# A change to a kernel

A Trainium2 kernel in Tile. Each change is traced through the code before it is run; then its result is given, and at the end why.

## The inputs

From the reference program:

~~~python
D_MODEL = 1024
BATCH = 1
SEQ = 128
DEPTH = 2
DEC_BATCH = 1
DEC_SEQ = 256
PAST_LEN = 128
GRID_W = 64
D_FF = 2816
S5_WIDTH = 512
S5_GROUP = 16
S5_GROUPS = S5_WIDTH // S5_GROUP
S5_STATE = 64
CONV_WIDTH = 256
CONV_K = 31
SG_WIDTH = 256
SG_CHUNK = 128
SG_HEADS = 4
SG_HEAD_DIM = SG_WIDTH // SG_HEADS
N_BRANCH = 3
IN_COLS = S5_WIDTH + 2 * CONV_WIDTH + 2 * SG_WIDTH
N_MOD = 9
EPS = 1e-6
kernel_name = 'hybrid_s5_conv_sgmlp_diffusion_step'
_first_inputs = setup_inputs
_narrow_inputs = setup_inputs
~~~

The reference program's inputs, by name, type and shape:

~~~text
x_prompt: float32 [1, 128, 1024]
x_sample: float32 [1, 256, 1024]
state_ssm: float32 [1, 2, 2, 32, 64, 2]
c: float32 [1, 1024]
c_ctx: float32 [1024]
w_mod: float32 [2, 1024, 9216]
b_mod: float32 [2, 9216]
norm_g: float32 [2, 3, 1024]
ffn_w1: float32 [2, 2, 1024, 5632]
ffn_w2: float32 [2, 2, 2816, 1024]
w_in: float32 [2, 1024, 1536]
w_gate: float32 [2, 1024, 3072]
b_gate: float32 [2, 3072]
s5_a_re: float32 [2, 2, 32, 64]
s5_a_im: float32 [2, 2, 32, 64]
s5_log_dt: float32 [2, 2, 32]
s5_b_re: float32 [2, 2, 32, 64, 16]
s5_b_im: float32 [2, 2, 32, 64, 16]
s5_c_re: float32 [2, 2, 32, 16, 64]
s5_c_im: float32 [2, 2, 32, 16, 64]
s5_d: float32 [2, 512]
s5_w_glu: float32 [2, 512, 512]
w_br_a: float32 [2, 512, 1024]
conv_w: float32 [2, 31, 256]
conv_b: float32 [2, 256]
conv_ln_g: float32 [2, 256]
conv_ln_b: float32 [2, 256]
w_br_b: float32 [2, 256, 1024]
sg_ln_g: float32 [2, 256]
sg_ln_b: float32 [2, 256]
sg_w: float32 [2, 4, 128, 128]
sg_b: float32 [2, 4, 128]
w_br_c: float32 [2, 256, 1024]
w_out: float32 [2, 1024, 1024]
final_g: float32 [1024]
~~~

## The kernel

This version passes the check below. Parts that the changes do not touch are left out, as marked.

~~~python
import math
from collections import deque
from functools import partial
from contextlib import ExitStack, nullcontext
import concourse.bass as bass
import concourse.tile as tile
from concourse import mybir
from concourse._compat import with_exitstack
from concourse.masks import make_identity
F32 = mybir.dt.float32
F32R = mybir.dt.float32r
I32 = mybir.dt.int32
AF = mybir.ActivationFunctionType
ALU = mybir.AluOpType
PSUM = bass.MemoryType.PSUM
DRAM = bass.MemoryType.DRAM
P = 128
DEPTH = 2
D = 1024
KD = D // P
NCTX = 128
NLAT = 256
NT = NCTX + NLAT
NX = NT + 2
SEGS = ((0, 0, NCTX), (1, NCTX, NT))
GRID_W = 64
DFF = 2816
FT = DFF // P
CHUNKS = ((0, 8), (8, 16), (16, 22))
NMOD = 9
EPS = 1e-6
G = 32
H = 16
PS = 64
TC = 8
CC = NCTX // TC
CL = NLAT // TC
NCH = CC + CL
EC = CC + 1
EL = CL + 1
NE = EC + EL
CONV_K = 31
PADW = CONV_K // 2
CW = NT + 3 * PADW
CO = CW - 2 * PADW
WU = 1024
MG = 2048
TWO_PI = 2.0 * math.pi
GELU_A = 0.044715
GELU_S = 2.0 * math.sqrt(2.0 / math.pi)
@with_exitstack
def hybrid_step(ctx: ExitStack, tc: tile.TileContext, I, pos_r, pos_c, y_prompt, y_sample, new_state):
# ... lines 53 to 55 left out
    cst = ctx.enter_context(tc.tile_pool(name="cst", bufs=1))
    wrp = ctx.enter_context(tc.tile_pool(name="wrp", bufs=3))
    whp = ctx.enter_context(tc.tile_pool(name="whp", bufs=3))
    hp = ctx.enter_context(tc.tile_pool(name="hp", bufs=1))
    ap_ = ctx.enter_context(tc.tile_pool(name="ap", bufs=9))
    tp = ctx.enter_context(tc.tile_pool(name="tp", bufs=2))
    mx = ctx.enter_context(tc.tile_pool(name="mx", bufs=1))
    sp = ctx.enter_context(tc.tile_pool(name="sp", bufs=1))
    ps_mm = ctx.enter_context(tc.tile_pool(name="ps_mm", bufs=4, space=PSUM))
    ps_ax = ctx.enter_context(tc.tile_pool(name="ps_ax", bufs=2, space=PSUM))
    ps_tb = ctx.enter_context(tc.tile_pool(name="ps_tb", bufs=2, space=PSUM))
    drm = ctx.enter_context(tc.tile_pool(name="drm", bufs=1, space=DRAM))
    def mm_bank():
        return ps_mm.tile([P, 512], F32, tag="mm", name="mm")
    def ax_bank():
        return ps_ax.tile([P, 512], F32, tag="ax", name="ax")
    def tb_bank():
        return ps_tb.tile([P, 512], F32, tag="tb", name="tb")
    def tmp(name, n=NT):
        if n <= 16:
            return tp.tile([P, n], F32, tag="tiny", name=name, bufs=8)
        return tp.tile([P, n], F32, tag="t", name=name, bufs=8)
    def c4(shape, name):
        return sp.tile(shape, F32, tag="c4", name=name, bufs=5)
    def c3(shape, name):
        return sp.tile(shape, F32, tag="c3", name=name, bufs=5)
    def c2(shape, name):
        return sp.tile(shape, F32, tag="c2", name=name, bufs=7)
    def m6(shape, name, dt=F32):
        return mx.tile(shape, dt, tag="m6", name=name, bufs=4)
    def s1(shape, name):
        return sp.tile(shape, F32, tag="s1", name=name, bufs=7)
    def tt(out, a, b, op, eng=None):
        (eng or dve).tensor_tensor(out, a, b, op=op)
    def mul(out, a, b, eng=None):
        tt(out, a, b, ALU.mult, eng)
    def add(out, a, b, eng=None):
        tt(out, a, b, ALU.add, eng)
    def sub(out, a, b, eng=None):
        tt(out, a, b, ALU.subtract, eng)
    def ts_(out, a, s1, s2=None, op0=ALU.mult, op1=None):
        if s2 is None:
            dve.tensor_scalar(out, a, s1, None, op0=op0)
        else:
            dve.tensor_scalar(out, a, s1, s2, op0=op0, op1=op1)
    def stt(out, a, s, b, op0=ALU.mult, op1=ALU.add):
        dve.scalar_tensor_tensor(out, a, s, b, op0=op0, op1=op1)
    def split(full, hi, lo):
        act.activation(hi, full, AF.Copy)
        sub(lo, full, hi.bitcast(F32))
    ident = cst.tile([P, P], F32, tag="ident", name="ident")
    make_identity(nc, ident)
    ones = cst.tile([P, P], F32, tag="ones", name="ones")
    pool.memset(ones, 1.0)
    eps_t = cst.tile([P, 1], F32, tag="eps", name="eps_t")
    pool.memset(eps_t, EPS)
    def transpose(out, in_, rows):
        pe.transpose(out, in_, ident[:rows, :rows])
    early = {"on": True}
    def ahead():
        return nullcontext() if early["on"] else tc.high_priority()
    def wraw(src, kt, ncol):
        raw = wrp.tile([P, WU], F32, tag="wr", name="wr")
        with ahead():
            nc.sync.dma_start(
                raw[:, : kt * ncol].rearrange("p (k c) -> p k c", c=ncol),
                src.rearrange("(k p) c -> p k c", p=P),
            )
        return raw
    def emit_unit(src, later=None):
        kt, ncol = src.shape[0] // P, src.shape[1]
        raw = wraw(src, kt, ncol)
        n = kt * ncol
        hi = whp.tile([P, WU], F32R, tag="wh", name="wh")
        lo = whp.tile([P, WU], F32R, tag="wl", name="wl")
        if later is None:
            with (ahead() if early["on"] else tc.high_priority(10)):
                split(raw[:, :n], hi[:, :n], lo[:, :n])
        else:
            act.activation(hi[:, :n], raw[:, :n], AF.Copy)
            for a in (slice(0, ncol), slice(ncol, n)):
                later.append(partial(sub, lo[:, a], raw[:, a], hi[:, a].bitcast(F32)))
        return (
            hi[:, :n].rearrange("p (k c) -> p k c", c=ncol),
            lo[:, :n].rearrange("p (k c) -> p k c", c=ncol),
        )
    LOOK = 2
# ... lines 143 to 145 left out
    def prefetch(i):
        while len(ready) <= min(i, len(seq) - 1):
            ready.append(emit_unit(seq[len(ready)]))
    def next_unit(src):
        i = state["i"]
        state["i"] = i + 1
        assert str(seq[i]) == str(src), (i, seq[i], src)
        prefetch(i + LOOK)
        u = ready[i]
        ready[i] = None
        return u
    def proj_srcs(srcs):
        n = srcs[0].shape[0] // P
        return [s[k0 * P : k1 * P, :] for k0, k1 in kparts(n) for s in srcs]
    def mm3(out, w, x, k, cols, first, last):
        wh, wl = w
        xh, xl = x
        pe.matmul(out, wh[:, k, cols], xh, start=first, stop=False)
        pe.matmul(out, wh[:, k, cols], xl, start=False, stop=False)
        pe.matmul(out, wl[:, k, cols], xh, start=False, stop=last)
        for _ in range(3):
            if small:
                small.popleft()()
    small = deque()
    def flush():
        while small:
            small.popleft()()
    def mcols(m):
        return slice(m * P, (m + 1) * P)
    tracks = []
    def track(gen, rate, start=0):
        tracks.append([gen, rate, -start * rate])
    def tick():
        flush()
        for t in list(tracks):
            t[2] += t[1]
            while t[2] >= 1.0:
                t[2] -= 1.0
                try:
                    next(t[0])
                except StopIteration:
                    tracks.remove(t)
                    break
    def drain():
        for t in tracks:
            for _ in t[0]:
                pass
        tracks.clear()
    def kparts(n):
        return [(k, min(k + 4, n)) for k in range(0, n, 4)]
    def proj(srcs, xs, nt=NT, kfirst=False, between=None):
        n = srcs[0].shape[0] // P
        out = [(mm_bank(), mm_bank()) for _ in srcs]
        for k0, k1 in kparts(n):
            for s, o in zip(srcs, out):
# ... lines 201 to 209 left out
                tick()
        return out if len(srcs) > 1 else out[0]
    x = [cst.tile([P, NT], F32, tag=f"x{k}", name=f"x{k}") for k in range(KD)]
    tok = {}
    def load_tokens():
        posr = tmp("posr", 4 * (NLAT // GRID_W)).rearrange("p (k r) -> p k r", k=4)
        posc = tmp("posc", 4 * GRID_W).rearrange("p (k c) -> p k c", k=4)
        raws = []
        for t in range(3):
            raw = c4([P, D], "xraw")
            src = I["x_prompt"][0] if t == 0 else I["x_sample"][0, (t - 1) * P : t * P, :]
            nc.sync.dma_start(raw, src)
            raws.append(raw)
        nc.scalar.dma_start(posr, pos_r)
        nc.scalar.dma_start(posc, pos_c)
        tok["x"] = raws, posr, posc
# ... lines 226 to 241 left out
    def vector_rows(l, q):
        rows = tmp("rows", P)
        rows2 = tmp("rowsb", P)[:76, :]
        q.dma_start(rows2[0:72, :], I["b_mod"][l].rearrange("(k p) -> k p", p=P))
# ... lines 246 to 257 left out
        ):
            src = (I[nm] if nm == "final_g" else I[nm][l]).rearrange(pat, p=P)
            q.dma_start(rows[r0 : r0 + src.shape[0], :], src)
            r0 += src.shape[0]
        return rows, rows2
    def load_vectors(l, rows, rows2):
        b = ax_bank()
        transpose(b[:, :P], rows, P)
        pv = cst.tile([P, P], F32, tag=f"pv{l}", name=f"pv{l}")
        act.activation(pv, b[:, :P], AF.Copy)
        pv_t.append(pv)
        b = ax_bank()
        transpose(b[:, :76], rows2, 76)
        bm = cst.tile([P, 76], F32, tag=f"bm{l}", name=f"bm{l}")
        act.activation(bm, b[:, :76], AF.Copy)
        bm_t.append(bm)
    def svec(l, i):
        return bm_t[l][:, 72 + i : 73 + i]
    silu_c = cst.tile([P, KD, 32], F32, tag="silu_c", name="silu_c")
    def cond_rows():
        pool.memset(silu_c, 0.0)
        crow = tmp("crow", P)[:16, :]
        nc.scalar.dma_start(crow[0:8, :], I["c_ctx"].rearrange("(k p) -> k p", p=P))
        nc.scalar.dma_start(crow[8:16, :], I["c"][0].rearrange("(k p) -> k p", p=P))
        return crow
    def load_cond(crow):
        b = ax_bank()
        transpose(b[:, :16], crow, 16)
        for s in range(2):
            act.activation(silu_c[:, :, s], b[:, 8 * s : 8 * s + 8], AF.Silu)
    mod_t = [cst.tile([P, 72, 2], F32, tag=f"mod{l}", name=f"mod{l}") for l in range(DEPTH)]
    sc_t = [[cst.tile([P, KD, 2], F32, tag=f"sc{l}{i}", name=f"sc{l}{i}") for i in range(3)] for l in range(DEPTH)]
    gt_t = [[cst.tile([P, KD, 2], F32, tag=f"gt{l}{i}", name=f"gt{l}{i}") for i in range(3)] for l in range(DEPTH)]
    def mod_group(l, q):
        half = isinstance(q, tuple)
        if half:
            c0 = q[1] * 512
            starts = [c0, c0 + 256, D + c0, D + c0 + 256]
            parts = [I["w_mod"][l][:, :MG].rearrange("r (a b c) -> r a b c", a=2, b=2)[:, :, q[1], :]]
        else:
            n = min(MG, NMOD * D - q * MG)
            starts = [q * MG + i * n // 4 for i in range(4)]
            parts = [I["w_mod"][l][:, q * MG + c : q * MG + c + WU] for c in range(0, n, WU)]
        w = WU * len(parts) // 4
        nb = w // P
        def load(k):
            raws = []
            for src in parts:
                raw = c4([P, WU], "modw") if half and k > 3 else m6([P, WU], "modw")
                dst = raw.rearrange("p (a c) -> p a c", a=2) if half else raw
                with ahead():
                    nc.sync.dma_start(dst, src[k * P : (k + 1) * P])
                raws.append(raw)
            return raws
        if half:
            loaded = [load(k) for k in range(KD)]
            yield
        b = ax_bank()
        for k in range(KD):
            raws = loaded[k] if half else load(k)
            for s in range(4):
                i, c = divmod(s * w, WU)
                pe.matmul(
                    b[32 * s : 32 * s + 32, :w],
                    silu_c[:, k, :],
                    raws[i][:, c : c + w],
                    start=(k == 0),
                    stop=(k == KD - 1),
                    skip_group_check=True,
                )
            yield
        ev = sp.tile([P, 512], F32, tag="c2", name="modev", bufs=7)
        act.activation(ev[:, :w], b[:, :w], AF.Copy)
        yield
        b2 = ax_bank()
        for j in range(nb):
            transpose(b2[:, j * P : (j + 1) * P], ev[:, j * P : (j + 1) * P], P)
        src = b2[:, :w].rearrange("p (b s r) -> p b s r", s=4, r=32)
        for s, c0 in enumerate(starts):
            j0 = c0 // P
            bias = bm_t[l][:, j0 : j0 + nb].unsqueeze(2).to_broadcast([P, nb, 2])
            add(mod_t[l][:, j0 : j0 + nb, :], src[:, :, s, 0:2], bias)
    pick = cst.tile([P, 2, 32], F32, tag="pick", name="pick")
    pool.memset(pick, 0.0)
    for s_ in range(2):
        pool.memset(pick[:, s_, s_ : s_ + 1], 1.0)
    def mod_wide(l, c0, n=WU):
        acc = [c4([P, WU], f"macc{s}") for s in range(2)]
        for k in range(KD):
            raw = m6([P, WU], "modw")
            nc.sync.dma_start(raw, I["w_mod"][l][k * P : (k + 1) * P, c0 : c0 + WU])
            for s in range(2):
                if k == 0:
                    act.activation(acc[s], raw, AF.Copy, scale=silu_c[:, k, s : s + 1])
                else:
                    stt(acc[s], raw, silu_c[:, k, s : s + 1], acc[s])
                yield
        w = WU // 4
        b = ax_bank()
        for s in range(4):
            for i in range(2):
                pe.matmul(
                    b[32 * s : 32 * s + 32, :w],
                    pick[:, i, :],
                    acc[i][:, s * w : (s + 1) * w],
                    start=(i == 0),
                    stop=(i == 1),
                    skip_group_check=True,
                )
        yield
        mod_out(l, b, [c0 + s * w for s in range(4)], w)
        yield
    def mod_out(l, b, starts, w):
        nb = w // P
        ev = sp.tile([P, 512], F32, tag="c2", name="modev", bufs=7)
        act.activation(ev[:, :w], b[:, :w], AF.Copy)
        b2 = ax_bank()
        for j in range(nb):
            transpose(b2[:, j * P : (j + 1) * P], ev[:, j * P : (j + 1) * P], P)
        src = b2[:, :w].rearrange("p (b s r) -> p b s r", s=4, r=32)
        for s, c0 in enumerate(starts):
            j0 = c0 // P
            bias = bm_t[l][:, j0 : j0 + nb].unsqueeze(2).to_broadcast([P, nb, 2])
            add(mod_t[l][:, j0 : j0 + nb, :], src[:, :, s, 0:2], bias)
    def mod_vec(l, i):
        return mod_t[l][:, 8 * i : 8 * i + 8, :]
    def norm_scale(l, i, k0=0, k1=KD):
        g = pv_t[l][:, 8 * i + k0 : 8 * i + k1].unsqueeze(2).to_broadcast([P, k1 - k0, 2])
        stt(sc_t[l][i][:, k0:k1, :], mod_vec(l, 3 * i + 1)[:, k0:k1, :], 1.0, g, op0=ALU.add, op1=ALU.mult)
    def gate_scale(l, i):
        ts_(gt_t[l][i], mod_vec(l, 3 * i + 2), 1.0 if i == 1 else 0.5)
    class Stats:
        def __init__(self):
            self.acc = None
            self.std = tmp("std", 4)
            self.loaded = False
        def on(self, m):
            sq = tmp("sq")
            act.activation(sq, x[m], AF.Square)
            if m == 0:
                self.acc = sq
            else:
                nacc = tmp("sqacc") if m == 1 else self.acc
                add(nacc, self.acc, sq)
                self.acc = nacc
            if m == 4 and not self.loaded:
                self.preload(sq)
        def preload(self, t):
            act.activation(self.std[:, 3:4], t[:, 0:1], AF.Sqrt, bias=eps_t)
            self.loaded = True
        def finish(self, b):
            cs = [slice(t * P, (t + 1) * P) for t in range(3)]
            for t in range(3):
                pe.matmul(b[:, t : t + 1], self.acc[:, cs[t]], ones[:, 0:1], start=True, stop=True)
            act.activation(self.std[:, :3], b[:, :3], AF.Sqrt, bias=eps_t, scale=1.0 / D)
            self.rstd = tmp("rstd", 4)
            dve.reciprocal(self.rstd, self.std)
    def diag_rows(cols):
        dg = tmp("diag")
        for t in range(3):
            ts_(dg[:, t * P : (t + 1) * P], ident, cols[:, t : t + 1])
        return dg
    def bcast_diag(dg):
        b = ax_bank()
        pe.matmul(b[:, :NT], ones, dg, start=True, stop=True)
        return b
    class Lead:
        def __init__(self, l, i):
            self.sh = mod_vec(l, 3 * i)
            self.sc = sc_t[l][i]
            self.st = Stats()
            self.xs = []
            self.hs = []
        def raw(self):
            k = len(self.xs)
            hi = ap_.tile([P, NX], F32R, tag="ah", name="xh")
            lo = ap_.tile([P, NX], F32R, tag="al", name="xl")
# ... lines 435 to 443 left out
        def steps(self):
# ... lines 445 to 452 left out
            for k in range(KD):
# ... lines 454 to 456 left out
                hi = hp.tile([P, NT], F32R, tag=f"hh{k}", name=f"hh{k}")
                lo = hp.tile([P, NT], F32R, tag=f"hl{k}", name=f"hl{k}")
# ... lines 459 to 468 left out
        def start(self):
            track(self.steps(), 1.0)
        def proj(self, src):
            return proj([src], self.xs, NX, True)
        def result(self, b):
            t = tmp("ld")
            s = tmp("lds", 2)
            with tc.high_priority():
                mul(t, b[:, :NT], self.rb)
                act.activation(s, b[:, NT:NX], AF.Copy)
            return t, s
    class First:
        def __init__(self):
            self.st = Stats()
            self.hs = []
        def root(self):
            self.st.finish(ax_bank())
            self.dg = diag_rows(self.st.rstd)
        def bcast(self):
            self.rb = bcast_diag(self.dg)
            self.xr = []
        def scale(self, k0):
            for k in range(k0, k0 + 4):
                t = ap_.tile([P, NX], F32, tag="al", name="xr")[:, :NT]
                mul(t, self.rb[:, :NT], x[k])
                self.xr.append(t)
        def half(self, k0, lows=()):
            sh, sc = mod_vec(0, 0), sc_t[0][0]
            def low(k):
                hi, lo = self.hs[k]
                sub(lo, self.xr[k], hi.bitcast(F32))
            for k in range(k0, k0 + 4):
                t = self.xr[k]
                hi = hp.tile([P, NT], F32R, tag=f"hh{k}", name=f"hh{k}")
                lo = hp.tile([P, NT], F32R, tag=f"hl{k}", name=f"hl{k}")
# ... lines 504 to 507 left out
                if k > k0:
                    low(k - 1)
                if k - k0 < len(lows):
                    lows[k - k0]()
            low(k0 + 3)
    def residual(l, i, m, b):
        for s, a, e in SEGS:
            stt(x[m][:, a:e], b[:, a:e], gt_t[l][i][:, m, s : s + 1], x[m][:, a:e])
    def a_pair():
        hi = ap_.tile([P, NX], F32R, tag="ah", name="ah")
        lo = ap_.tile([P, NX], F32R, tag="al", name="al")
        return hi[:, :NT], lo[:, :NT]
    def ffn_srcs(l, j):
        w1 = I["ffn_w1"][l, j]
        w2 = I["ffn_w2"][l, j]
        for c0, c1 in CHUNKS:
            for f in range(c0, c1, 2):
                gu = [w1[:, f * P : (f + 2) * P], w1[:, DFF + f * P : DFF + (f + 2) * P]]
                if f == 0 and (l, j) == (0, 0):
                    yield from proj_srcs(gu)
                else:
                    for s in gu:
                        yield from proj_srcs([s])
            for n in range(4):
                yield from proj_srcs([w2[c0 * P : c1 * P, n * 2 * P : (n + 1) * 2 * P]])
    def ffn(l, j, i, ld, nxt, more=None):
        w1 = I["ffn_w1"][l, j]
        w2 = I["ffn_w2"][l, j]
        lead = 0 if more else 4
        if lead:
            ld.start()
        for ci, (c0, c1) in enumerate(CHUNKS):
            acts = []
            for f in range(c0, c1, 2):
                gu = [w1[:, f * P : (f + 2) * P], w1[:, DFF + f * P : DFF + (f + 2) * P]]
                sg = []
                av = []
                if f == 0 and more:
                    bg, bu = proj(gu, ld.hs, NT, True, more)
                else:
                    bg = ld.proj(gu[0]) if f < lead else proj([gu[0]], ld.hs)
                    bu = None
                for m in range(2):
                    if f < lead:
                        t, sh = ld.result(bg[m])
                        for s, a, e in SEGS:
                            act.activation(t[:, a:e], t[:, a:e], AF.Silu, bias=sh[:, s : s + 1])
                    else:
                        t = tmp("sg")
                        act.activation(t, bg[m][:, :NT], AF.Silu)
                    sg.append(t)
                if bu is None:
                    bu = ld.proj(gu[1]) if f == 0 else proj([gu[1]], ld.hs, kfirst=f == 2)
                for m in range(2):
                    if f < lead - 2:
                        t, sh = ld.result(bu[m])
                        for s, a, e in SEGS:
                            stt(t[:, a:e], t[:, a:e], sh[:, s : s + 1], sg[m][:, a:e], op0=ALU.add, op1=ALU.mult)
                    else:
                        t = tmp("av")
                        mul(t, bu[m][:, :NT], sg[m])
                    av.append(t)
                for m in range(2):
                    hl = a_pair()
                    split(av[m], *hl)
                    acts.append(hl)
            last = ci == len(CHUNKS) - 1
            final = isinstance(nxt, Final)
            for n in range(4):
                if final and last and n == 2:
                    track(nxt.steps(), 1.0)
                bs = proj([w2[c0 * P : c1 * P, n * 2 * P : (n + 1) * 2 * P]], acts)
                if last and n == 2 and not final:
                    drain()
                for m in range(2):
                    residual(l, i, 2 * n + m, bs[m])
                    if last:
                        nxt.st.on(2 * n + m)
                        if n >= 2 or final:
                            nxt.raw()
        if not final:
            while len(nxt.xs) < KD:
                nxt.raw()
    ms_d = [drm.tile([P, G, 2, P], F32, tag=f"ms{l}", name=f"ms{l}") for l in range(DEPTH)]
    my_d = [drm.tile([P, G, 2, P], F32, tag=f"my{l}", name=f"my{l}") for l in range(DEPTH)]
    k_d = [drm.tile([G, H, 15, H], F32, tag=f"kd{l}", name=f"kd{l}") for l in range(DEPTH)]
    mi_d = [drm.tile([P, G, P], F32, tag=f"mi{l}", name=f"mi{l}") for l in range(DEPTH)]
    rot_d = [drm.tile([P, 4, 2, G // 4, NE], F32, tag=f"rot{l}", name=f"rot{l}") for l in range(DEPTH)]
    rho_d = [drm.tile([P, 4, G // 4, NE], F32, tag=f"rhod{l}", name=f"rhod{l}") for l in range(DEPTH)]
    px_d = [drm.tile([P, 2, 2, TC, G], F32, tag=f"px{l}", name=f"px{l}") for l in range(DEPTH)]
    NG = DEPTH * G
    rho = cst.tile([P, NG], F32, tag="rho", name="rho")
    q_t = cst.tile([P, 2, NG], F32, tag="q_t", name="q_t")
    e8 = cst.tile([P, 2, NG], F32, tag="e8", name="e8")
    LO, HI = slice(0, PS), slice(PS, P)
    def cmul(o_r, o_i, a, b, shape, alloc):
        t1 = alloc(shape, "cm1")
        t2 = alloc(shape, "cm2")
        mul(t1, a[0], b[0])
        mul(t2, a[1], b[1])
        sub(o_r, t1, t2)
        t3 = alloc(shape, "cm1")
        t4 = alloc(shape, "cm2")
        mul(t3, a[0], b[1])
        mul(t4, a[1], b[0])
        add(o_i, t3, t4)
# ... lines 614 to 628 left out
    MAGIC = 12582912.0
    def exp_(out, a, w):
        xx, kk, rr, pp = (w[:, i] for i in range(4))
        ts_(xx, a, -87.0, 88.0, op0=ALU.max, op1=ALU.min)
        ts_(kk, xx, 1.0 / LN2)
        ts_(kk, kk, MAGIC, op0=ALU.add)
# ... lines 635 to 649 left out
    def s5_params_in(q):
        raw = c2([NG, 3, 2, PS], "s5raw")
        ldt = tmp("s5ldt", 2)[:NG, :]
        for l in range(DEPTH):
            r = slice(l * G, (l + 1) * G)
            q.dma_start(raw[r, 0], I["s5_a_re"][l].rearrange("d g p -> g d p"))
            q.dma_start(raw[r, 1], I["s5_a_im"][l].rearrange("d g p -> g d p"))
            q.dma_start(ldt[r, :], I["s5_log_dt"][l].rearrange("d g -> g d"))
        return raw, ldt
    def s5_params(raw, ldt):
        q = nc.gpsimd
        pool.tensor_copy(raw[:, 2], ldt.unsqueeze(2).to_broadcast([NG, 2, PS]))
        yield
        yield
        b = tb_bank()
        for i in range(3):
            transpose(b[:, i * NG : (i + 1) * NG], raw[:, i].rearrange("r d p -> r (d p)"), NG)
        a3 = s1([P, 3, NG], "a3")
        act.activation(a3.rearrange("p i n -> p (i n)"), b[:, : 3 * NG], AF.Copy)
        are, aim, dtb = a3[:, 0], a3[:, 1], a3[:, 2]
        small = c4([P, 18, NG], "small")
        u, mag, th, kk, r, y, sn, cs, t, t2, den, nr = (small[:, i] for i in range(12))
        e1, e2, e4 = small[:, 12:14], small[:, 14:16], small[:, 16:18]
        yield from exp_(t, dtb, small[:, 12:16])
        dve.tensor_copy(dtb, t)
        mul(u, are, dtb)
        yield from exp_(mag, u, small[:, 12:16])
        mul(t, mag, mag)
        mul(t, t, t)
# ... lines 679 to 688 left out
        mul(y, r, r)
        def horner(acc, cf):
            ts_(acc, y, cf[0], cf[1], op0=ALU.mult, op1=ALU.add)
            for n, c_ in enumerate(cf[2:]):
                mul(acc, acc, y)
                ts_(acc, acc, c_, op0=ALU.add)
                if n % 3 == 2:
                    yield
        f = math.factorial
        yield
        yield from horner(sn, [(-1.0) ** n / f(2 * n + 1) for n in range(7, -1, -1)])
        yield from horner(cs, [(-1.0) ** n / f(2 * n) for n in range(7, -1, -1)])
        mul(sn, sn, r)
# ... lines 702 to 782 left out
    GB = 8
    GS = 4
# ... lines 785 to 792 left out
        def load_bc(gb):
            gs = slice(gb * GB, (gb + 1) * GB)
            braw = s1([P, 2, GB, H], "braw")
            for i, nm in enumerate(("s5_b_re", "s5_b_im")):
                for d in range(2):
                    q.dma_start(braw[d * PS : (d + 1) * PS, i], I[nm][l, d, gs].rearrange("g p h -> p g h"))
            cr = s1([P, 2, 2, PS], "cr")
            for i, nm in enumerate(("s5_c_re", "s5_c_im")):
                for d in range(2):
                    q.dma_start(cr[:, i, d, :], I[nm][l, d, gs].rearrange("g h p -> (g h) p"))
            return braw, cr
# ... lines 804 to 835 left out
                def pexp(tab, i):
                    v = tab[:, i, :, g0 + s0 : g0 + s0 + GS]
                    return v.rearrange("p n g -> p g n").unsqueeze(3).to_broadcast(sh)
                def vec(v):
                    return v[:, s0 : s0 + GS, :H].unsqueeze(2).to_broadcast(sh)
# ... lines 841 to 920 left out
    def gelu_sig(t, src):
        act.activation(t, src, AF.Square, scale=math.sqrt(GELU_A))
        stt(t, t, 1.0, src, op0=ALU.add, op1=ALU.mult)
        act.activation(t, t, AF.Sigmoid, scale=GELU_S)
    def cols(w, c0):
        return w[:, c0 : c0 + 2 * P]
    def jc(v):
        return v.rearrange("p (j c) -> p j c", j=TC)
    LAST = [
# ... lines 930 to 934 left out
        for c0 in (0, 256, 1024, 1280, 768, 512):
# ... lines 936 to 947 left out
    def mixer(l, ld, nxt):
# ... lines 949 to 957 left out
        zd = drm.tile([G, H, TC, NCH], F32, tag=f"z_d{l}", name="z_d")
        yd = drm.tile([NT, G * H], F32, tag=f"y_d{l}", name="y_d")
# ... lines 960 to 975 left out
        U = m6([P, G, NCH], "U")
# ... lines 977 to 982 left out
        def fl(v):
            return v.rearrange("p g e -> p (g e)")
        def load_to(q):
            d = st5[q]
            d["rot"] = c3([P, 2, GB, NE], "m_rot")
            tq.dma_start(d["rot"], rot_d[l][:, q])
            d["rh"] = c2([P, GB, NE], "m_rho")
            tq.dma_start(d["rh"], rho_d[l][:, q])
            d["ms"] = []
            for s in range(2):
                t = c4([P, GS, 2, P], "m_ms")
                tq.dma_start(t, ms_d[l][:, q * GB + s * GS : q * GB + (s + 1) * GS])
                d["ms"].append(t)
        def state_in():
            b = tb_bank()
            for i in range(2):
                transpose(b[:, i * G : (i + 1) * G], srow[:, :, :, i].rearrange("g d p -> g (d p)"), G)
            act.activation(h0.rearrange("p r g -> p (r g)"), b[:, : 2 * G], AF.Copy)
        def to_state(q):
            d = st5[q]
            gs = slice(q * GB, (q + 1) * GB)
            XS = c3([P, 2, GB, NE], "m_xs")
# ... lines 1005 to 1007 left out
            def product(i, g, b):
                pe.matmul(
                    b[:, g * NCH : (g + 1) * NCH],
                    d["ms"][g // GS][:, g % GS, i, :],
                    U[:, q * GB + g, :],
                    start=True,
                    stop=True,
                )
            def take(i, b):
                bv = b[:, : GB * NCH].rearrange("p (g c) -> p g c", c=NCH)
                act.activation(XS[LO, i, :, 1:EC], bv[LO, :, :CC], AF.Copy)
                act.activation(XS[LO, i, :, EC + 1 :], bv[LO, :, CC:], AF.Copy)
                act.activation(XS[HI, i, :, 1:EC], bv[HI, :, CC - 1 :: -1], AF.Copy)
                act.activation(XS[HI, i, :, EC + 1 :], bv[HI, :, NCH - 1 : CC - 1 : -1], AF.Copy)
# ... lines 1022 to 1060 left out
        def load_from(q):
            d = st5[q]
            d["my"] = []
            for s in range(2):
                t = c4([P, GS, 2, P], "m_my")
                tq.dma_start(t, my_d[l][:, q * GB + s * GS : q * GB + (s + 1) * GS])
                d["my"].append(t)
            d["mi"] = c4([P, GB, P], "m_mi")
            tq.dma_start(d["mi"], mi_d[l][:, q * GB : (q + 1) * GB])
# ... lines 1070 to 1087 left out
            def take():
                ysb = c2([P, TC, 4, H], "m_ysb")
                bv = b.rearrange("p (g i h) -> p i g h", g=4, h=H)
                yv = yd.rearrange("(c i) f -> c i f", i=TC)
                for half in range(2):
                    r = slice(64 * half, 64 * half + NCH)
                    act.activation(ysb[r], bv[r], AF.Copy)
                    f0 = q * P + 64 * half
                    bq.dma_start(yv[:, :, f0 : f0 + 64], ysb[r].rearrange("c i g h -> c i (g h)"))
                d["yt"] = c2([P, 3, P], "m_yt")
                gq.dma_start(d["yt"], yd[:, q * P : (q + 1) * P].rearrange("(t p) f -> p t f", p=P))
# ... lines 1099 to 1115 left out
        def ctx_states():
            b = tb_bank()
            for i in range(2):
                transpose(b[:G, i * P : (i + 1) * P], fin[:, i, :], P)
            frow = s1([P, 2, PS, 2], "frow")[:G]
            for i in range(2):
                act.activation(
                    frow[:, :, :, i], b[:G, i * P : (i + 1) * P].rearrange("g (d p) -> g d p", d=2), AF.Copy
                )
            gq.dma_start(new_state[0, l].rearrange("d g p r -> g d p r"), frow)
        sg = {}
        def sg_prep():
            sg["w"] = c2([P, 4, P], "sgw")
            gq.dma_start(sg["w"], I["sg_w"][l].rearrange("h q k -> q h k"))
            sg["b"] = s1([P, 2, P], "sgb")
            for h in range(4):
                gq.dma_start(
                    sg["b"][(h % 2) * 64 : (h % 2) * 64 + 64, h // 2, :], I["sg_b"][l, h].partition_broadcast(64)
                )
        def sg_weights():
            b = tb_bank()
            for h in range(4):
                transpose(b[:, h * P : (h + 1) * P], sg["w"][:, h, :], P)
            sg["wt"] = c2([P, 4, P], "sgt")
            act.activation(sg["wt"].rearrange("p h q -> p (h q)"), b, AF.Copy)
# ... lines 1141 to 1153 left out
        def sg_gelu():
            v = sg["v"]
            sg["g"] = c3([P, 3 * 2 * P], "vga")
            gelu_sig(sg["g"], v.rearrange("p t c -> p (t c)"))
        def sg_norm():
# ... lines 1159 to 1169 left out
            dve.reciprocal(rs, rs)
            nb = tmp("vnb", 3)
            stt(nb, mv[:, :, 0], -1.0, rs, op0=ALU.mult, op1=ALU.mult)
            for t in range(3):
                act.activation(
                    v[:, t, :], v[:, t, :], AF.Identity, scale=rs[:, t : t + 1], bias=nb[:, t : t + 1]
                )
        us = []
        def sg_u(part):
            if part == 0:
                for m in range(2):
                    g_ = tmp("ga")
                    gelu_sig(g_, us[m])
                    sg[m] = g_
            else:
                for m in range(2):
                    mul(us[m], us[m], sg[m])
# ... lines 1187 to 1202 left out
        def sg_out():
            yct = m6([P, 4, NT], "yc", F32R)
            ss = []
            for m in range(2):
# ... lines 1207 to 1220 left out
        def conv_taps(j0, j1):
            for j in range(j0, j1):
                for m, pad in enumerate(pads):
                    w = pv[:, 58 + 2 * j + m : 59 + 2 * j + m]
                    if j == 0:
                        acc = tmp("cacc", CO)
                        ts_(acc, pad[:, 0:CO], w, pv[:, 52 + m : 53 + m], op0=ALU.mult, op1=ALU.add)
                        cv.append(acc)
                    else:
                        stt(cv[m], pad[:, j : j + CO], w, cv[m])
        cst_ = {}
        def conv_mean():
            b = ax_bank()
            cst_["b"] = b
            for m in range(2):
                pe.matmul(b[:, :CO], ones, cv[m], start=(m == 0), stop=(m == 1))
        def conv_center():
            cst_["sq"] = []
            for m in range(2):
                stt(cv[m], cst_["b"][:, :CO], -1.0 / 256, cv[m])
                s = tmp("csq", CO)
                act.activation(s, cv[m], AF.Square)
                cst_["sq"].append(s)
            add(cst_["sq"][0], *cst_["sq"])
        TOK = (0, NCTX + PADW, NCTX + PADW + P)
        def conv_var():
            b = ax_bank()
            for t in range(3):
                c = slice(TOK[t], TOK[t] + P)
                pe.matmul(b[:, t : t + 1], cst_["sq"][0][:, c], ones[:, 0:1], start=True, stop=True)
            sd = tmp("csd", 3)
            act.activation(sd, b[:, :3], AF.Sqrt, bias=eps_t, scale=1.0 / 256)
            rs = tmp("crs", 3)
            dve.reciprocal(rs, sd)
            cst_["dg"] = diag_rows(rs)
        def conv_bcast():
            cst_["rb"] = bcast_diag(cst_["dg"])
        def conv_scale():
            cst_["cn"] = []
            for m in range(2):
                cn = tmp("cn")
                for a, c0, n in ((0, 0, NCTX), (NCTX, NCTX + PADW, NLAT)):
                    mul(cn[:, a : a + n], cst_["rb"][:, a : a + n], cv[m][:, c0 : c0 + n])
                act.activation(cn, cn, AF.Identity, scale=pv[:, 54 + m : 55 + m], bias=pv[:, 56 + m : 57 + m])
                s = tmp("cs")
                act.activation(s, cn, AF.Sigmoid)
                cst_["cn"].append((cn, s))
        def conv_out():
            ybt = m6([P, 4, NT], "yb", F32R)
            for m, (cn, s) in enumerate(cst_["cn"]):
                mul(cn, cn, s)
                hl = ybt[:, 2 * m], ybt[:, 2 * m + 1]
                split(cn, *hl)
                ybs.append(hl)
        def side():
            f = lambda fn, *a: (fn, a)
            tap = [f(conv_taps, j, min(j + 3, CONV_K)) for j in range(0, CONV_K, 3)]
            plan = [
                [f(sg_weights)],
# ... lines 1280 to 1321 left out
        state_in()
        track(side(), 1.0)
        bu = ld.proj(cols(w_in, 1024))
        for m in range(2):
# ... lines 1326 to 1355 left out
        for m in range(2):
            pad = pads[m]
            c0 = 2 * PADW + NCTX
            mul(pad[:, PADW : PADW + NCTX], ba[m][:, :NCTX], sig[m][:, :NCTX])
            mul(pad[:, c0 : c0 + NLAT], ba[m][:, NCTX:NT], sig[m][:, NCTX:])
        def gate(br, n):
            bs = proj([cols(w_gate, br * D + n * 2 * P)], hs)
            out = []
            for m in range(2):
                i = br * KD + 2 * n + m
                out.append((bs[m][:, :NT], pv[:, 24 + i : 25 + i]))
            return out
        acc = [None] * KD
        for n in range(4):
            gts = []
# ... lines 1371 to 1376 left out
            for m in range(2):
                i = 2 * n + m
                acc[i] = ap_.tile([P, NT], F32, tag="ah" if i < 4 else "al", name="acc")
                mul(acc[i], bs[m][:, :NT], gts[m])
        gbs = []
        for n in range(4):
            if n % 2 == 0:
                gbt = m6([P, 4, NT], "gate_b")
            for m, (src, bias) in enumerate(gate(1, n)):
                gt = gbt[:, 2 * (n % 2) + m]
# ... lines 1387 to 1391 left out
        def merge(m, bank, g):
            with tc.high_priority():
                mul(g, bank, g)
            add(acc[m], acc[m], g)
            terms[m] -= 1
            if terms[m] == 0:
                hi = hp.tile([P, NT], F32R, tag=f"hh{m}", name=f"hh{m}")
                lo = hp.tile([P, NT], F32R, tag=f"hl{m}", name=f"hl{m}")
                split(acc[m], hi, lo)
                merged[m] = hi, lo
        gts = []
# ... lines 1403 to 1414 left out
                    s = tmp("cs")
                    act.activation(s, bs[m][:, :NT], AF.Sigmoid)
                    y = ygs[2 * n + m]
                    mul(y, y, s)
                    hl = a_pair()
                    split(y, *hl)
                    yfs.append(hl)
            else:
                bs = proj([cols(I["w_br_" + op][l], n * 2 * P)], yfs if op == "a" else ybs)
                for m in range(2):
                    i = 2 * n + m
                    merge(i, bs[m][:, :NT], gts[i] if op == "a" else gbs[i])
        drain()
        first = proj([cols(I["w_out"][l], n * 2 * P) for n in range(2)], merged)
        for n in range(4):
            bs = first[n] if n < 2 else proj([cols(I["w_out"][l], n * 2 * P)], merged)
            for m in range(2):
                residual(l, 1, 2 * n + m, bs[m])
                nxt.st.on(2 * n + m)
                nxt.raw()
    def mod_all(l, qs, after):
        for q in qs:
            yield from mod_group(l, q)
            after(l, q)
    def mod_wides(l, qs, after):
        for q in qs:
            for c0 in range(q * MG, min((q + 1) * MG, NMOD * D), WU):
                yield from mod_wide(l, c0)
            after(l, q)
    def after_mod(l, q):
        if isinstance(q, tuple):
            norm_scale(l, 0, 4 * q[1], 4 * q[1] + 4)
        elif q == 0:
            norm_scale(l, 0)
        elif q == 1:
            gate_scale(l, 0)
        elif q == 2:
            norm_scale(l, 1)
            gate_scale(l, 1)
        elif q == 3:
            norm_scale(l, 2)
        else:
            gate_scale(l, 2)
    def tables(l):
        if l == 0:
            yield from s5_params(*s5_params_in(nc.gpsimd))
        yield from s5_tables(l)
    for l in range(DEPTH):
        seq += list(ffn_srcs(l, 0)) + list(mixer_srcs(l)) + list(ffn_srcs(l, 1))
    class Final:
        def __init__(self):
            self.st = Stats()
            self.xo = []
        def raw(self):
            k = len(self.xo)
            t = hp.tile([P, NT], F32, tag=f"hh{k}", name=f"xo{k}")
            ts_(t, x[k], pv_t[0][:, 120 + k : 121 + k])
            self.xo.append(t)
        def turn(self, ks, banks):
            for t, b in enumerate(banks):
                for k in ks:
                    transpose(b[:, (k % 4) * P : (k % 4 + 1) * P], self.xo[k][:, t * P : (t + 1) * P], P)
        def steps(self):
            yield
            self.lo = [ax_bank(), ax_bank(), tb_bank()]
            self.turn(range(4), self.lo)
            yield
            self.hi = [tb_bank(), mm_bank(), mm_bank()]
            yield
            self.turn((4, 5), self.hi)
            yield
        def out(self):
            self.st.finish(mm_bank())
            self.turn((6, 7), self.hi)
            for t in range(3):
                o = wrp.tile([P, D], F32, tag="wr", name=f"yo{t}")
                r = self.st.rstd[:, t : t + 1]
                ts_(o[:, :512], self.lo[t], r)
                act.activation(o[:, 512:], self.hi[t], AF.Copy, scale=r)
                dst = y_prompt[0] if t == 0 else y_sample[0, (t - 1) * P : t * P, :]
                (nc.sync if t != 1 else nc.scalar).dma_start(dst, o)
    crow = cond_rows()
    load_tokens()
    rows0 = vector_rows(0, nc.gpsimd)
    ld = First()
    mods = mod_all(0, [(0, 0)], after_mod)
    with tc.manual_schedule(engines={mybir.EngineType.Activation, mybir.EngineType.DVE, mybir.EngineType.SP}):
        load_cond(crow)
# ... lines 1503 to 1521 left out
        prefetch(1)
        rest = mod_all(0, [(0, 1)], after_mod)
        next(rest)
        ld.scale(4)
    def second_half():
        yield from rest
        ld.half(4)
        yield
    def settled():
        yield
        early["on"] = False
        yield
    def other_vectors():
        rows1 = vector_rows(1, nc.sync)
        yield
        load_vectors(1, *rows1)
        yield
    second = second_half()
    parts = deque((0, 0, 1, 2, 1, 2, 3, 1))
    def more():
        for _ in range(parts.popleft() if parts else 0):
            next(second)
    track(settled(), 1.0, 2)
    track(other_vectors(), 0.25, 8)
    for l in range(DEPTH):
        if l == 0:
            track(mod_all(0, [1], after_mod), 0.6)
            track(mod_all(0, [2, 3], after_mod), 0.4, 20)
            track(tables(0), 1.9, 8)
        else:
            track(tables(1), 1.6, 8)
            track(mod_all(1, [3, 4], after_mod), 0.5, 10)
        nxt = Lead(l, 1)
        ffn(l, 0, 0, ld, nxt, None if l else more)
        ld, nxt = nxt, Lead(l, 2)
        mixer(l, ld, nxt)
        if l == 0:
            track(mod_all(0, [4], after_mod), 1.0)
            track(mod_all(1, [0], after_mod), 0.4, 14)
            track(mod_wides(1, [1, 2], after_mod), 1.2, 4)
        ld, nxt = nxt, Lead(l + 1, 0) if l + 1 < DEPTH else Final()
        ffn(l, 1, 2, ld, nxt)
        ld = nxt
    ld.out()
_INS = [
    "x_prompt", "x_sample", "state_ssm", "c", "c_ctx", "w_mod", "b_mod", "norm_g", "ffn_w1", "ffn_w2",
    "w_in", "w_gate", "b_gate", "s5_a_re", "s5_a_im", "s5_log_dt", "s5_b_re", "s5_b_im", "s5_c_re", "s5_c_im",
    "s5_d", "s5_w_glu", "w_br_a", "conv_w", "conv_b", "conv_ln_g", "conv_ln_b", "w_br_b",
    "sg_ln_g", "sg_ln_b", "sg_w", "sg_b", "w_br_c", "w_out", "final_g",
]
_OUTS = [
    ((1, NCTX, D), "float32"),
    ((1, NLAT, D), "float32"),
    ((1, DEPTH, 2, G, PS, 2), "float32"),
]
def _positions():
    import numpy as np
    quarter = D // 4
    omega = (1.0 / (np.float32(10000.0) ** (np.arange(quarter, dtype=np.float32) / np.float32(quarter)))).astype(
        np.float32
    )
    def emb(n):
        ang = np.arange(n, dtype=np.float32)[:, None] * omega[None, :]
        e = np.concatenate([np.sin(ang), np.cos(ang)], axis=-1).astype(np.float32)
        return np.ascontiguousarray(e.T.reshape(4, P, n).transpose(1, 0, 2))
    return emb(NLAT // GRID_W), emb(GRID_W)
def kernel(**inputs):
    import numpy as _np
    import concourse.bacc as _bacc
    import concourse.tile as _tile
    from concourse import mybir as _mybir
    from concourse.bass_utils import run_bass_kernel_spmd as _run
    nc = _bacc.Bacc("TRN2", target_bir_lowering=False, num_devices=1)
    arrays, ins, pos, args = {}, {}, [], []
    for name in _INS:
        a = _np.ascontiguousarray(inputs[name])
        arrays[f"in_{name}_dram"] = a
        ins[name] = nc.dram_tensor(
            f"in_{name}_dram", a.shape, _mybir.dt.from_np(a.dtype), kind="ExternalInput"
        ).ap()
    for name, a in zip(("pos_r", "pos_c"), _positions()):
        arrays[f"in_{name}_dram"] = a
        pos.append(nc.dram_tensor(f"in_{name}_dram", a.shape, F32, kind="ExternalInput").ap())
    for i, (shape, dtype) in enumerate(_OUTS):
        dt = _mybir.dt.from_np(_np.dtype(dtype))
        args.append(nc.dram_tensor(f"out_{i}_dram", shape, dt, kind="ExternalOutput").ap())
    with _tile.TileContext(nc) as tc:
        hybrid_step(tc, ins, *pos, *args)
    r = _run(nc, [arrays], core_ids=[0])
    return tuple(r.results[0][f"out_{i}_dram"] for i in range(len(_OUTS)))
~~~

## The check

Each version is built for the chip and then run in the instruction-level simulator with its race detector on. The run must end, and the outputs must be finite and agree with the reference within bounds. A version can fail by a data race, a semaphore race, a deadlock, NaN or inf, wrong values, a read of memory that it has not written, or a refusal by the build. The simulator fills memory that was never written with NaN and refuses most reads of bytes that still belong to an earlier tile. Tile gives a tile its slot at its first write; tiles of one tag take their slots in the order in which the code first writes them, while other ready work may be reordered; a deadlock over slots is found when the kernel is built. The race detector takes semaphore waits and drains, with what follows from them, as order. Queue order serves between TensorE's matmuls and transposes, except in the row-tile case below; on another engine it does not order a compute instruction's write after an earlier compute instruction's read, whatever the distance. It also counts as data races, when nothing orders them, two engines on one PSUM bank and 32-partition quadrant, reads included; two matmuls from different row tiles of one tiling mode into one bank and quadrant; and two Pool instructions in which different Q7 cores both read or both write the same 16 partitions, the cores being counted from each operand's start partition. A wait on an engine's compute instruction covers its earlier compute instructions. Most reads of SBUF or PSUM bytes last written under another tensor's name are refused, padding included.

## Change 1, to the kernel above

~~~diff
--- before.py
+++ after.py
@@ -342,20 +342,25 @@
     for s_ in range(2):
         pool.memset(pick[:, s_, s_ : s_ + 1], 1.0)
     def mod_wide(l, c0, n=WU):
-        acc = [c4([P, WU], f"macc{s}") for s in range(2)]
+        if n == WU:
+            acc = [c4([P, WU], f"macc{s}") for s in range(2)]
+        else:
+            both = m6([P, 2, n], "maccs")
+            acc = [both[:, s] for s in range(2)]
         for k in range(KD):
-            raw = m6([P, WU], "modw")
-            nc.sync.dma_start(raw, I["w_mod"][l][k * P : (k + 1) * P, c0 : c0 + WU])
+            raw = m6([P, n], "modw")
+            nc.sync.dma_start(raw, I["w_mod"][l][k * P : (k + 1) * P, c0 : c0 + n])
             for s in range(2):
                 if k == 0:
                     act.activation(acc[s], raw, AF.Copy, scale=silu_c[:, k, s : s + 1])
                 else:
                     stt(acc[s], raw, silu_c[:, k, s : s + 1], acc[s])
                 yield
-        w = WU // 4
+        w = 2 * P
+        bands = n // w
         b = ax_bank()
-        for s in range(4):
-            for i in range(2):
+        for i in range(2):
+            for s in range(bands):
                 pe.matmul(
                     b[32 * s : 32 * s + 32, :w],
                     pick[:, i, :],
@@ -365,16 +370,17 @@
                     skip_group_check=True,
                 )
         yield
-        mod_out(l, b, [c0 + s * w for s in range(4)], w)
+        mod_out(l, b, [c0 + s * w for s in range(bands)], w)
         yield
     def mod_out(l, b, starts, w):
         nb = w // P
+        rows = 32 * len(starts)
         ev = sp.tile([P, 512], F32, tag="c2", name="modev", bufs=7)
-        act.activation(ev[:, :w], b[:, :w], AF.Copy)
+        act.activation(ev[:rows, :w], b[:rows, :w], AF.Copy)
         b2 = ax_bank()
         for j in range(nb):
-            transpose(b2[:, j * P : (j + 1) * P], ev[:, j * P : (j + 1) * P], P)
-        src = b2[:, :w].rearrange("p (b s r) -> p b s r", s=4, r=32)
+            transpose(b2[:, j * rows : (j + 1) * rows], ev[:rows, j * P : (j + 1) * P], rows)
+        src = b2[:, : nb * rows].rearrange("p (b s r) -> p b s r", b=nb, r=32)
         for s, c0 in enumerate(starts):
             j0 = c0 // P
             bias = bm_t[l][:, j0 : j0 + nb].unsqueeze(2).to_broadcast([P, nb, 2])
@@ -1436,10 +1442,13 @@
         for q in qs:
             yield from mod_group(l, q)
             after(l, q)
-    def mod_wides(l, qs, after):
+    def mod_wides(l, qs, after, n=WU):
         for q in qs:
-            for c0 in range(q * MG, min((q + 1) * MG, NMOD * D), WU):
-                yield from mod_wide(l, c0)
+            c0, end = q * MG, min((q + 1) * MG, NMOD * D)
+            while c0 < end:
+                m = min(n, end - c0)
+                yield from mod_wide(l, c0, m)
+                c0 += m
             after(l, q)
     def after_mod(l, q):
         if isinstance(q, tuple):
@@ -1550,15 +1559,17 @@
             track(tables(0), 1.9, 8)
         else:
             track(tables(1), 1.6, 8)
-            track(mod_all(1, [3, 4], after_mod), 0.5, 10)
+            track(mod_wides(1, [3], after_mod, 768), 1.1, 6)
         nxt = Lead(l, 1)
         ffn(l, 0, 0, ld, nxt, None if l else more)
         ld, nxt = nxt, Lead(l, 2)
         mixer(l, ld, nxt)
         if l == 0:
-            track(mod_all(0, [4], after_mod), 1.0)
+            track(mod_wides(0, [4], after_mod), 2.0)
             track(mod_all(1, [0], after_mod), 0.4, 14)
-            track(mod_wides(1, [1, 2], after_mod), 1.2, 4)
+            track(mod_wides(1, [1, 2], after_mod), 1.6, 12)
+        else:
+            track(mod_wides(1, [4], after_mod), 0.8, 4)
         ld, nxt = nxt, Lead(l + 1, 0) if l + 1 < DEPTH else Final()
         ffn(l, 1, 2, ld, nxt)
         ld = nxt
~~~

### Trace

1. The hunks in order.
   - `mod_wide`: for `n < WU`, one m6 tile `maccs` [P, 2, n] replaces the two c4 accumulators. `raw` becomes [P, n], `w = 2 * P`, `bands = n // w`, and the matmul loops swap (i outside, s inside). Touches tags m6 and c4 and one `ax` bank.
   - `mod_out`: `rows = 32 * len(starts)` limits the evacuation and the transposes. Touches `ev` (tag c2) and `b2` (tag ax).
   - `mod_wides`: a width parameter `n` and a while loop over columns.
   - The main loop: for l=1, `mod_wides(1, [3], after_mod, 768)` replaces `mod_all(1, [3, 4])`. After mixer 0, `(0, [4])` becomes wide at rate 2.0 and `(1, [1, 2])` gets rate 1.6, start 12. After mixer 1, a new track `mod_wides(1, [4], after_mod), 0.8, 4`.

2. Column ranges.
   - q=3: c0=6144, end=min(8192, 9216)=8192. m=768 (6144), m=768 (6912), m=min(768, 512)=512 (7680), then c0=8192 ends the loop. Bands are 3, 3 and 2, and 256 divides each width.
   - q=4: 8192 to 9216, one pass of 1024 with 4 bands.
   - q=1, 2: two passes of 1024 each.
   - Together the passes cover every column the old code covered.

3. Matmul bands. For n=768, `b[32 * s : 32 * s + 32, :256]` is written for s=0,1,2 with i=0, then again with i=1. Does a later `start=True` clear an earlier band's bits in the same bank? The Trainium skill's PSUM page says `first_mm` clears the bank only on the quadrants that the matmul writes. Each band is exactly one quadrant, so band 1's start leaves band 0's bits alone, and the i=1 matmul adds. All the matmuls contract over 128 partitions, so they are column tiles and not different row tiles. Closed by `b[32 * s : 32 * s + 32, :w]`.

4. Partial rows.
   - rows=96: the activation writes `ev[:96, :256]` from `b[:96, :256]`, all of it written by the bands.
   - The transposes take `ev[:96, 0:128]` and `ev[:96, 128:256]` with `ident[:96, :96]`, into `b2[:, 0:96]` and `b2[:, 96:192]`.
   - `src` covers 192 columns, viewed as b=2, s=3, r=32. `src[:, :, s, 0:2]` is [P, 2, 2], as is the bias.
   - rows=64 gives 128 columns with s=2; rows=128 gives the old layout.
   - The unwritten rows of `ev` and `b` are never read.

5. m6 size and order. `maccs` takes 2 x 768 x 4 = 6144 bytes; `U` takes 32 x 48 x 4 = 6144. The slot size does not grow. The first write of `raw` 0 is its DMA and the first write of `maccs` is the k=0 activation, so the order is raw 0, maccs, raw 1 and so on. Could `maccs` starve the raws? It holds one of four slots; each raw is released after its two accumulating operations, which need no later raw. No cycle on these lines. Whether `s5_tables` uses m6 beside it is left out.

6. c4 and ax after mixer 0. Two wide generators can be live: two accumulators each, four of the five c4 slots. A wide pass holds its bank `b` from its matmuls until the `modev` activation, across one yield. `mod_group(1, 0)` may hold the other bank over eight steps. A second wide `b` then waits for the first one's evacuation, which needs only a c2 slot, and `b2` follows. No cycle is visible in the printed lines.

7. Timing of the `(0, [4])` results. A 1024-wide pass yields 16 times in the k loop, once after the matmuls and once after `mod_out`. `after(l, q)` therefore runs in the 19th `next`. At rate 2.0 that is tick 10. `gate_scale(0, 2)` must be traced before `residual(0, 2, ...)`.

8. When is that first residual? `ffn` walks chunk (0, 8) with f=0,2,4,6, each with a gate and an up projection. D=1024 gives n=8, and `kparts(8)` gives two parts. The printed `tick()` stands in the body of `for s, o in zip(srcs, out)`, so it runs once per part and source: 8 projections x 2 = 16 ticks. The first `w2` projection has 8 row blocks and adds 2 ticks. `residual(l, i, 2 * n + m, bs[m])` then follows after tick 18. For l=0, 10 is before 18, so this track closes.

9. Part of `proj` is left out, so the tick count needs a check. In ffn(0, 0), `mod_all(0, [1])` at 0.6 must trace `gate_scale(0, 0)` before the same residual. Its generator yields 8 + 1 times and runs `after` in the 10th `next`, at tick 17 of 18. That fits one tick per unit, though it does not exclude more. The printed nesting gives one.

10. `(1, [3])`. Passes of 18 yields each make 54 yields, with `after` in the 55th `next`. The rate is 1.1 with start 6. `norm_scale(1, 2)` is read only in ffn(1, 1). ffn(1, 0) calls `drain()` at `last and n == 2 and not final`, where `nxt` is a `Lead`, so this finishes before the mixer. Closed by that `drain()`.

11. `(1, [4])`. The track is made after mixer 1, whose own `drain()` is already past, with credit `-start * rate` = -3.2.
    - Tick 1 gives -2.4.
    - Tick 4 gives 0.0.
    - Tick 6 gives 1.6, the first `next`.
    - Tick 18 has given 0.8 x 18 - 3.2 = 11.2, so 11 calls.
    - The 19th call, which runs `gate_scale(1, 2)`, needs 0.8T - 3.2 >= 19, so T = 28.

    At tick 18 the generator is still in the k loop, around k=5.

12. What does the residual read then? `ffn(1, 1, 2, ...)` calls `residual(1, 2, m, b)`, which uses `gt_t[l][i][:, m, s : s + 1]` = `gt_t[1][2]`. Its only printed writer is `gate_scale(1, 2)`, called from `after_mod` with q=4. The removed `mod_all(1, [3, 4])` used to run that writer to its end before mixer 1. Here all eight residuals of chunk 0 fall at ticks 18, 20, 22 and 24, each before tick 28.

13. Could something force the track earlier? The `drain()` in `ffn` has `not final`, and `nxt` is `Final()` here; it would also come only in the last chunk. `ld.start()` merely adds another track. Could Tile reorder the later write ahead of the read? Dependencies follow the traced order, so the write of `gt_t[1][2]` comes after those reads as a write-after-read. The tile has its own tag `gt12`, and no earlier contents exist under that name.

14. Weighing. The bands, partial transposes and m6 sizes all hold. The deciding fault is the schedule of the new l=1 track: `stt` takes `gt_t[1][2]` as scalar before anything has written it, on every schedule, since it lies in the trace order. The forecast is a read of never-written memory, which should be refused as such before the NaN could reach an output. The one reservation is the left-out part of `proj`: extra ticks there could move the write early enough.

Verdict before the run: it reads memory that it has not written, or goes out of bounds (chance of passing: 10 in 100).

### Result

The version read memory that it had not written, or went out of bounds.

~~~text
RuntimeError: Attempt to read data for sbuf tensor gt12_123 (id: 31) accessed memory that's uninitialized
~~~

## Trying a fix

Steps 11 and 12 already found this: the message's `gt12_123` is the tile with tag `gt12`, `gt_t[1][2]`, read by `residual` before `gate_scale(1, 2)` writes it. The repair must move tick 28 below 18; only the new track's rate is at fault.

~~~diff
--- before.py
+++ after.py
@@ -1570,5 +1570,5 @@
             track(mod_wides(1, [1, 2], after_mod), 1.6, 12)
         else:
-            track(mod_wides(1, [4], after_mod), 0.8, 4)
+            track(mod_wides(1, [4], after_mod), 2.0, 4)
         ld, nxt = nxt, Lead(l + 1, 0) if l + 1 < DEPTH else Final()
         ffn(l, 1, 2, ld, nxt)
~~~

The credit after T ticks is 2T - 8, so the 19th call, with `gate_scale(1, 2)`, falls in tick 14, before the first residual after tick 18. Four ticks are spare, and the wide (0, [4]) track already runs at this rate. The risk is slot order: two c4 accumulators, m6 raws and two `ax` banks now meet the `Lead` steps sooner, and those lines are partly left out. A hidden second fault stays possible, but passing is likelier. Chance of passing: 87 in 100.

The patched version passed the check.

The run confirms that the higher rate cures the fault in the simulator; the patched version was not run on a chip. The ticks 14 and 18 are counts that rest in part on the left-out lines of `proj`, and the run did not show them. All the change's parts stay; the last gate track is spread over fewer ticks. "must move tick 28 below 18" is too strict: the residual follows tick 18, so a call in tick 18 would do. That the `Lead` steps meet this track's slots rests partly on left-out lines. The run did not isolate them.

## Why change 1 failed

The rule is from the code: generator calls are emitted by tick count, and a write traced after the read cannot feed it. Before the change, `mod_all(1, [3, 4], after_mod)` ran the writer during `ffn(1, 0, ...)`, whose `drain()` would have finished it before the mixer in any case. A chip would be harmed (not run): the gates would scale the residual by whatever SBUF held.

The trace in hindsight. The forecast of the trace was right, by the true cause. Steps 11 and 12 decided it.

Step 6 is false: "Two wide generators can be live". `(0, [4])` ends in call 19, at tick 10, while `1.6, 12` gives `(1, [1, 2])` its first call only at tick 13, so neither pair of accumulators nor second wide `b` belongs to two live generators.

Steps 8 and 9 rested on the left-out part of `proj` for one tick per part and source. Both results fit this count, which supports setting aside step 14's reservation about extra ticks. The patched version bears out the bands, partial transposes and tag use in the simulator only.

Step 10's "is read only in ffn(1, 1)" does not follow from the printed lines: mixer 1 already calls `nxt.raw()` on `Lead(1, 2)`, whose body is left out and likely applies that scale. Its conclusion stands, since the `drain()` it names comes before mixer 1. No second fault showed.

To carry over. When a table's producer is moved to a rate-driven generator track, count the `next` calls up to its last write and the ticks up to the first reader, and check whether a `drain()` still stands between them.
